# A change to a kernel

A Trainium2 kernel in raw Bass. Each change is traced through the code before it is run; then its result is given, and at the end why.

## The inputs

From the reference program:

~~~python
D_MODEL = 1024
BATCH = 1
SEQ = 256
DEPTH = 1
D_MIX = D_MODEL
D_MLSTM = D_MIX // 2
D_DIFF = D_MIX - D_MLSTM
ML_HEADS = 4
ML_HD = D_MLSTM // ML_HEADS
CONV_W = 4
CHUNK = 128
DA_HEADS = 4
DA_VD = D_DIFF // DA_HEADS
DA_QD = DA_VD // 2
Q_BLOCK = 128
REL_BUCKETS = 32
REL_MAX_DIST = 128
N_GROUPS = 4
EXP_PER_GROUP = 8
N_EXPERTS = N_GROUPS * EXP_PER_GROUP
TOP_K_FINE = 2
D_FF_EXP = 512
EPS = 1e-6
SUBLN_EPS = 1e-5
IN_COLS = 3 * D_MLSTM + 3 * D_DIFF
DEPTH_2 = 2
PLE_DIM = 256
D_FF = 2816
ROPE_THETA = 10000.0
RET_THETA = 10000.0
N_NORMS = 7
A_HEADS = 4
A_DK = 128
A_DV = 128
A_CHUNK = 64
B_Q_HEADS = 8
B_KV_HEADS = 2
B_HEAD_DIM = 64
B_WINDOW = 128
B_BLOCK = 128
C_HEADS = 4
C_DK = 256
C_DV = 512
C_CHUNK = 128
N_EVEN = (DEPTH_2 + 1) // 2
N_ODD = DEPTH_2 // 2
A_KW = A_HEADS * A_DK
A_VW = A_HEADS * A_DV
B_QW = B_Q_HEADS * B_HEAD_DIM
B_KW = B_KV_HEADS * B_HEAD_DIM
EVEN_IN = 2 * A_KW + 2 * A_VW + B_QW + 2 * B_KW
EVEN_OUT = A_VW + B_QW
C_KW = C_HEADS * C_DK
def setup_inputs(seed=0):
    out = dict(first_inputs(seed))
    for name, value in second_inputs(seed + 1).items():
        if name != "x":
            out[name + "_2"] = value
    return out
def setup_inputs(seed=0):
    import zlib
    import numpy as np
    out = dict(_drawn_inputs(seed))
    spreads = {}
    factors = {'b_rg': 3.401,
     'b_re': 3.521,
     'hgrn_lb_2': 6.872,
     'conv_b': 5.058,
     'm_norm_g': 3.312,
     'm_skip': 12.664,
     'da_norm_g': 2.976,
     'norm2_g': 2.815}
    for name, (base, spread) in spreads.items():
        noise = np.random.default_rng([zlib.crc32(name.encode()), seed]).standard_normal(out[name].shape)
        drawn = base * np.exp(spread * noise) if base else spread * noise
        out[name] = __import__('jax').numpy.asarray(drawn.astype(out[name].dtype))
    for name, factor in factors.items():
        out[name] = (out[name] * factor).astype(out[name].dtype)
    return out
~~~

## The kernel

This version passes the check below. Parts that the changes do not touch are left out, as marked.

~~~python
from contextlib import ExitStack
import numpy as np
import concourse.bass as bass
from concourse import mybir
ALU = mybir.AluOpType
ACT = mybir.ActivationFunctionType
F32 = mybir.dt.float32
F32R = mybir.dt.float32r
I32 = mybir.dt.int32
AX = mybir.AxisListType.X
P = 128
T = 256
NT = T // P
D = 1024
KC = D // P
UNIT = 2048
RING = 6
# ... lines 18 to 20 left out
E = 32
CAP = 64
ROUNDS = T // CAP
# ... lines 24 to 29 left out
COLS = {}
def _table(entries):
    parts, at = [], 0
# ... lines 33 to 48 left out
        ("slot", np.tile(np.arange(CAP) - BIG, 2)[None, :] * np.ones((P, 1))),
# ... lines 50 to 81 left out
def two_block_kernel(nc, a, out):
# ... lines 83 to 86 left out
    with ctx:
# ... lines 88 to 90 left out
        def sig(name):
            if name not in signals:
                signals[name] = ctx.enter_context(nc.semaphore(name))
            return signals[name]
# ... lines 95 to 102 left out
        arena_at = (nc.sbuf_base + 31) // 32 * 32
        arena = sb("arena", [P, 12288])
        scr = sb("scr", [P, 2048])
# ... lines 106 to 112 left out
        acc = ctx.enter_context(nc.psum_tensor("acc", [P, 4, 512], F32))
        pw = ctx.enter_context(nc.psum_tensor("pw", [P, 4, 512], F32))
        def two(ap):
            return ap.rearrange("p (c t) -> p c t", c=2)
        def cst(name):
            c0, n = COLS[name]
            if name in ALWAYS_NAMES:
                return cA[:, c0:c0 + n]
            return cB[:, c0:c0 + n]
        ident = cst("ident")
# ... lines 123 to 131 left out
        a_row, nm_row, mx_row = (scr[0:NH, k * T:(k + 1) * T] for k in range(3))
# ... lines 133 to 137 left out
        dlog = [a_.rearrange("p (c j) -> p c j", c=2) for a_ in (scr[:, 0:768], arena[:, 8192:8960])]
        dmix, dmixT = scr[:, 768:1152], scr[:, 1152:1536]
        btile = gb[:, :].rearrange("p (h j) -> p h j", h=NH)
        gbias = sm[:, 0:2]
        lamq = sm[:, 2:6]
        relb = sm[:, 6:10]
# ... lines 144 to 157 stand in the diff
        h2 = arena[:, 4096:6144].rearrange("p (t k f) -> p t k f", t=NT, k=KC)
# ... lines 159 to 165 stand in the diff
        qb, kb = arena[:, 3072:4096], arena[:, 4096:4352]
        ia = arena[:, 4352:5376].rearrange("p (t n) -> p t n", t=NT)
        vb = arena[:, 5376:5632].rearrange("p (t n) -> p t n", t=NT)
        qr, kr = arena[:, 5632:6656], arena[:, 6656:7168]
        kd, bsum, eb, ks = (arena[:, 7680 + 1024 * k:8704 + 1024 * k] for k in range(4))
        oh = bsum.rearrange("p (t h d) -> p t h d", t=NT, h=NH)
        swl = [scr[:, 384 * k:384 * (k + 1)] for k in range(2)]
        swt = [scr[:, 768 + 384 * k:768 + 384 * (k + 1)] for k in range(2)]
# ... lines 174 to 176 left out
        ratt = [scr[:, 1280 + 384 * k:1664 + 384 * k] for k in range(2)]
        rope = ((arena[:, 7168:7424], arena[:, 7680:7936], arena[:, 7168:7424], arena[:, 7424:7680]),
                (scr[:, 512:768], scr[:, 768:1024], scr[:, 0:256], scr[:, 256:512]))
        trig_in = (arena[:, 7936:8192], scr[:, 1024:1280])
# ... lines 181 to 186 left out
        def cols_unit(w, c0):
            return w[:, c0:c0 + 256].rearrange("(k p) n -> p k n", p=P)
        def rows_unit(w, k0):
            return w[k0 * P:(k0 + 2) * P, :].rearrange("(k p) n -> p k n", p=P)
        block = ctx.enter_context(nc.Block())
        FIRST_ORDER = (0, 1, 2, 3, 6, 8, 10, 7, 9, 11, 4, 5)
# ... lines 193 to 198 stand in the diff
        for l in range(2):
            for name, count in (("ffn1", 33), ("mix_in", 11 if l == 0 else 24), ("mix_out", 4 if l == 0 else 8),
                                ("ffn2", 33), ("ple_proj", 1), ("ple_gate", 4)):
                UB[(l, name)] = n
                n += count
        def norm_col(l, n, c):
            k = (l * 7 + n) * KC + c
# ... lines 206 to 212 left out
            def more(self, name, n=1):
                self.seen[name] = self.seen.get(name, 0) + n
                self.eng.wait_ge(sig(name), self.seen[name])
# ... lines 216 to 218 left out
        def _(sp):
            w = Waits(sp)
            def load(ep, u, src, it=0, shape="p k n -> p (k n)"):
                sp.wait_ge(sig(f"{ep}_used"), it * RING + (u + 1))
                if not isinstance(it, int):
                    sp.wait_ge(sig("x_loaded"), 16)
                slot = u % RING
                k = src.shape[1]
                dst = raw[:, slot, :].rearrange("p (k n) -> p k n", k=k)
                sp.dma_start(dst[:, :, 0:src.shape[2]], src).then_inc(sig(f"{ep}_landed{slot}"), 16)
# ... lines 229 to 237 left out
            def expert_unit(n, x, dst_slot=None, landed="m_landed"):
# ... lines 239 to 245 left out
                slot = M_SLOT[n] if dst_slot is None else dst_slot
# ... lines 247 to 251 left out
            for n in range(8):
                sp.wait_ge(sig("a_used"), RING + last_on[M_SLOT[n] % RING] + 1)
                expert_unit(n, of_pair(n))
            sp.wait_ge(sig("a_used"), RING + NA)
# ... lines 256 to 268 left out
            nr = sp.value_load(nrounds_i[0:1, 0:1], min_val=0, max_val=ROUNDS - 1)
            with sp.If(nr > 0):
                with sp.Fori(0, nr) as r:
                    with sp.Fori(0, PAIRS) as q:
                        for n in range(PU):
                            sp.wait_ge(sig("m_used"), r * (PAIRS * PU) + q * PU + ((PAIRS - 1) * PU + n + 1))
# ... lines 275 to 279 left out
            for u in range(2):
                sp.wait_ge(sig("m_used"), nr * (PAIRS * PU) + ((PAIRS - 1) * PU + M_SLOT.index(u) + 1))
                sp.wait_ge(sig("x_loaded"), 16)
                sp.dma_start(raw[:, u, :].rearrange("p (k n) -> p k n", k=KC), cols_unit(w1, u * FF)).then_inc(sig(f"b_landed{u}"), 16)
# ... lines 284 to 311 left out
            for t in range(NT):
                for half in range(2):
                    sp.wait_ge(sig("out_ready"), 2 * t + half + 1)
                    part = slice(half * 512, (half + 1) * 512)
                    sp.dma_start(out_v[:, t, part], x[:, t, part]).then_inc(sig("out_stored"), 16)
            sp.wait_ge(sig("out_stored"), 64)
        @block.gpsimd
        def _(pool):
# ... lines 320 to 341 left out
            small(gbias[0:NH, :], bass.AP(a["b_mgate"].tensor, 0, [[1, NH], [NH, 2]]), "mweights")
            small(lamq[0:64, :], bass.AP(a["lambda_qk"].tensor, 0, [[1, 64], [64, 4]]), "mweights")
# ... lines 344 to 348 left out
            small(btile, bass.AP(scratch_dram.tensor, 0, [[1, P], [384, NH], [1, T]]), "btile")
            w.more("btile_used")
            gain(a["norm2_g"], 0)
            small(wr[:, :, 0:4], a["w_rg"][0].rearrange("(p c) g -> p c g", c=KC), "router")
            small(wr[:, :, 4:36], a["w_re"][0].rearrange("(p c) g j -> p c (g j)", c=KC), "router")
            small(br[:, 0:4], bass.AP(a["b_rg"].tensor, 0, [[0, P], [1, 4]]), "router")
# ... lines 355 to 360 stand in the diff
                gain(a["norm_g_2"], (l * 7 + 1) * D)
                if l == 0:
                    pos_dst = arena[:, 7168:7424].bitcast(I32)
                else:
                    pos_dst = scr[:, 512:768].bitcast(I32)
                w.more("pos_space")
                small(pos_dst, bass.AP(a["positions_2"].tensor, 0, [[0, P], [1, T]]), "pos")
                if l == 0:
                    small(sinks, bass.AP(a["attn_sinks_2"].tensor, 0, [[0, P], [1, 8]]), "pos")
# ... lines 370 to 372 left out
                gain(a["norm_g_2"], (l * 7 + 3) * D)
                if l == 1:
                    for b in range(8):
                        w.more("out_high")
                        c = (2 * b + 8) % 16
                        pool.tensor_tensor(al[:, c:c + 2, :], two(go[:, b * 512:(b + 1) * 512]),
                                           rd[:, c:c + 2, :], ALU.subtract).then_inc(sig("act_ready"), 1)
                w.more("gain_free")
                gain(a["norm_g_2"], (l * 7 + 5) * D)
# ... lines 382 to 386 left out
        def _(pe):
            w = Waits(pe)
            def mm(out, lhs, rhs, start=True, stop=True):
                return pe.matmul(out, lhs, rhs, start=start, stop=stop, skip_group_check=True)
# ... lines 391 to 468 left out
            pe.sem_inc(sig("a_used"), RING)
# ... lines 470 to 477 left out
            for t in range(NT):
                w.more("xn_ready")
                for c in range(KC):
                    last = pe.transpose(pw[:, c // 2, (c % 2) * T + t * P:(c % 2) * T + (t + 1) * P],
                                        xn[:, t, c * P:(c + 1) * P], ident)
                    if t == 0 and c == KC - 1:
                        w.more("gain_rows", 32)
                        pe.transpose(acc[:, 2, 0:P], vrow[:, 0:P], ident).then_inc(sig("gains_turned"), 1)
# ... lines 486 to 543 left out
            pe.transpose(acc[:, 0, 0:P], vrow[:, P:2 * P], ident).then_inc(sig("rows_turned"), 1)
# ... lines 545 to 548 left out
            mm(acc[0:NH, 3, 0:384], relb[0:33, :], cst("buckets")[0:33, :]).then_inc(sig("psum_for_dve"), 1)
# ... lines 550 to 567 left out
            mm(acc[:, 1, 16:18], cst("mask3")[0:64, P:2 * P], sm[0:64, 88:90]).then_inc(sig("psum_for_act"), 1)
# ... lines 569 to 574 left out
            mm(acc[0:NH, 0, T:2 * T], ident[0:2 * NH, NH:2 * NH], both_gates).then_inc(sig("psum_for_dve"), 1)
# ... lines 576 to 629 left out
            pe.wait_ge(sig("a_used"), NA + RING)
            keep_clock(17, pw[:, 3, :])
            turn_tokens(lambda t, c: h2[:, t, c, :], "h2_ready", 2)
            w.more("h2T", 4)
            w.more("router", 64)
            for t in range(NT):
                for c in range(KC):
                    last = mm(acc[:, 0, t * 36:(t + 1) * 36], h2T[:, c, t * P:(t + 1) * P], wr[:, c, :], c == 0, c == KC - 1)
            last.then_inc(sig("psum_for_dve"), 1)
            keep_clock(22, pw[:, 3, :])
            w.more("masks")
            ones = cst("mask3")[:, P:2 * P]
            mm(acc[:, 1, 0:32], cst("before"), masks[:, 0, :])
            mm(acc[:, 1, 32:64], cst("before"), masks[:, 1, :], True, False)
# ... lines 644 to 670 stand in the diff
                        if k % 4 == 3:
                            last.then_inc(sig("m_used"), 1)
            def turn_gated(e):
                for c in range(4):
                    last = pe.transpose(pw[:, GU_BANK[e], c * P:(c + 1) * P], gu[:, c:512:4], ident)
                last.then_inc(sig("gu_turned"), 1)
            def down(i):
                for j in range(2):
                    for e in range(2):
                        landed(8 + 2 * j + e, i)
                    for cc in range(2):
                        c = 2 * j + cc
# ... lines 683 to 743 stand in the diff
                for t in range(NT):
                    keep_clock(idle[t], acc[:, 0, :] if t else pw[:, 3, :])
                    w.more("diag_ready")
                    for c in range(KC):
# ... lines 748 to 799 left out
            def even():
# ... lines 801 to 815 left out
                def logits(s):
# ... lines 817 to 820 left out
                    for h in (2 * s, 2 * s + 1):
                        rows_ = slice(64 * (h % 2), 64 * (h % 2) + 64)
# ... lines 823 to 967 left out
        def _(act):
# ... lines 969 to 998 left out
            act.activation(sm[:, 13:14], sm[:, 11:12], ACT.Sqrt, scale=1.0 / D, bias=sm[:, 168:169]).then_inc(sig("rms_ready"), 1)
            split("a", 0)
            w.more("gains_turned")
            act.activation(vcol[:, 0:P], acc[:, 2, 0:P], ACT.Copy).then_inc(sig("vcol"), 1)
            w.more("vcol")
            highs(lambda c: vcol[:, 112 + c:113 + c], KC)
            def evac_in(p):
# ... lines 1006 to 1010 left out
                elif u < 10:
                    act.activation(pF[:, u * 512:(u + 1) * 512], src, ACT.Copy).then_inc(sig("proj_evac"), 1)
                else:
                    act.activation(vd[:, :, (u - 10) * 256:(u - 9) * 256], src.rearrange("p (t n) -> p t n", t=NT),
                                   ACT.Copy).then_inc(sig("proj_evac"), 1)
            def num_copy(h):
# ... lines 1017 to 1019 left out
                act.activation(sm[:, 32:40].rearrange("p (t h) -> p t h", t=NT)[:, :, h:h + 1], src[:, :, P:P + 1],
                               ACT.Copy).then_inc(sig("den_copied"), 1)
                w.more("den_copied")
                act.activation(ob[:, :, h, :], src[:, :, 0:P], ACT.Copy).then_inc(sig("heads_copied"), 1)
# ... lines 1024 to 1032 left out
            def diff_copies(h):
                w.more("weights_turned_psum")
                turned = acc[:, 0, :] if h < 3 else pw[:, 2, :]
                act.activation(dmixT, turned[:, 0:384], ACT.Copy).then_inc(sig("weights_turned"), 1)
                w.more("heads_ready")
                b = acc[:, 1, (h % 2) * T:(h % 2 + 1) * T] if h < 3 else pw[:, 3, 0:T]
                act.activation(ob2[:, :, h, :], b.rearrange("p (t d) -> p t d", t=NT), ACT.Copy).then_inc(sig("heads_copied"), 1)
            def gated_highs(heads):
                for h in heads:
                    w.more("head_gated")
                    act.activation(ah[:, 8 + h, :], arena[:, F_C + h * T:F_C + (h + 1) * T], ACT.Copy).then_inc(sig("high"), 1)
            w.passed("first_tile")
            for p in range(1, 7):
                split("a", p)
                if p == 6:
                    w.more("qk_psum")
                    act.activation(qm.rearrange("p (b n) -> p b n", b=2), acc[:, 0:2, :], ACT.Copy).then_inc(sig("qm"), 1)
                if p >= 2:
                    evac_in(p - 2)
                if p == 3:
                    w.more("rows_turned")
                    act.activation(vcol[:, P:2 * P], acc[:, 0, 0:P], ACT.Copy).then_inc(sig("vcol"), 1)
# ... lines 1055 to 1059 left out
            act.activation(both_gates, acc[0:2 * NH, 0, 0:T], ACT.Copy).then_inc(sig("gates_copied"), 1)
# ... lines 1061 to 1063 left out
            act.activation(vt1[:, :, :, 0:P], acc[:, 2:4, :].rearrange("p t (h d) -> p t h d", h=NH), ACT.Copy).then_inc(sig("vt1"), 1)
            w.more("dve_result")
            act.activation(scr[0:NH, 1024:1280], scr[0:NH, 1280:1536], ACT.Exp, scale=-1.0).then_inc(sig("gate_exp"), 1)
            w.more("gate_exp")
            act.activation(scr[0:NH, 1280:1536], scr[0:NH, 1024:1280], ACT.Ln, bias=1.0).then_inc(sig("act_result"), 1)
            evac_in(5)
            w.more("psum_for_act")
            act.activation(gb[:, :].rearrange("p (b n) -> p b n", b=2), pw[:, 2:4, :], ACT.Copy).then_inc(sig("bias_ready"), 1)
# ... lines 1072 to 1112 left out
            for h in range(NH):
                act.activation(ah[:, 12 + h, :], pw[:, h // 2, (h % 2) * T:(h % 2 + 1) * T], ACT.Copy,
# ... lines 1115 to 1117 left out
            def sum_root(t, factor=1.0):
                w.more("sum_ready")
                act.activation(sm[:, 12 + t:13 + t], sm[:, 10 + t:11 + t], ACT.Sqrt, scale=factor / D,
                               bias=eps_col(factor)).then_inc(sig("rms_ready"), 1)
            def square_x(t, to=junk):
                for half in range(2):
                    w.more("x_new")
                    part = slice(half * 512, (half + 1) * 512)
                    act.activation(to[:, t, part], x[:, t, part], ACT.Square,
                                   accum_out=sm[:, 152 + 2 * t + half:153 + 2 * t + half]).then_inc(sig("squares"), 1)
                sum_root(t)
            sqrt_table()
            for t in range(NT):
                square_x(t, junk1)
# ... lines 1132 to 1164 stand in the diff
            for t in range(NT):
                square_x(t)
            for t in range(NT):
                square_x(t)
            split("b", 1)
# ... lines 1170 to 1172 left out
            def norm_in(col):
                highs(col, KC)
            def ffn(l, n, idx):
                u0, done = UB[(l, f"ffn{n}")], idx * FB
                norm_in(lambda c: norm_col(l, 4 * (n - 1), c))
                def activate(par, it, b):
                    act.wait_ge(sig("ff_gate"), it * 2 + (done + b + 1))
                    g = scr[:, par * 512:(par + 1) * 512]
                    act.activation(g, g, ACT.Silu).then_inc(sig("ff_silu"), 1)
                    act.wait_ge(sig("ff_hid"), it * 2 + (done + b + 1))
                    act.activation(ah[:, 8 + 2 * par:10 + 2 * par, :],
                                   two(scr[:, 1024 + par * 512:1536 + par * 512]), ACT.Copy).then_inc(sig("ff_high"), 1)
# ... lines 1185 to 1199 left out
                if n == 2:
                    w.more("p_turned")
                    act.activation(ah[:, 12:14, :], two(pw[:, 0, :]), ACT.Copy).then_inc(sig("high"), 1)
                ahead(u0 + 35, 1)
                residual_rms(u0 + 32, 4.0, n == 1)
            def residual_rms(u, factor, normed=True):
                sqrt_table()
                for t in range(NT):
# ... lines 1208 to 1211 left out
                    for half in range(2):
                        if half == 1:
                            w.more("gained")
                        act.activation(junk[:, t, half * 512:(half + 1) * 512], acc[:, 2 * t + half, :], ACT.Square,
                                       accum_out=sm[:, 152 + 2 * t + half:153 + 2 * t + half]).then_inc(sig("squares"), 1)
# ... lines 1217 to 1219 left out
            def gated_rms(u, normed):
                for t in range(NT):
# ... lines 1222 to 1226 left out
                    for half in range(2):
                        act.activation(sg[:, t, half * 512:(half + 1) * 512], acc[:, 2 * t + half, :], ACT.Sigmoid).then_inc(sig("ple_gate"), 1)
                    sqrt_table()
                    for half in range(2):
                        w.more("ple_y")
                        act.activation(junk[:, t, half * 512:(half + 1) * 512], sg[:, t, half * 512:(half + 1) * 512], ACT.Square,
                                       accum_out=sm[:, 152 + 2 * t + half:153 + 2 * t + half]).then_inc(sig("squares"), 1)
# ... lines 1234 to 1241 left out
            def ple(l):
# ... lines 1243 to 1245 left out
                act.activation(pp[:, 0, :].rearrange("p (b n) -> p b n", b=2), pw[:, 0:2, :], ACT.Copy).then_inc(sig("pp_ready"), 1)
                used("b", v0)
                act.activation(pp[:, 1, 0:512], pw[:, 2, :], ACT.Copy).then_inc(sig("pp_ready"), 1)
# ... lines 1249 to 1254 left out
            def even():
# ... lines 1256 to 1260 left out
                def evac(p):
# ... lines 1262 to 1267 left out
                    elif j == 10:
                        act.activation(kb, src[:, 0:T], ACT.Copy).then_inc(sig("kb"), 1)
                        w.more("kb")
                        ins = act.activation(vb, src[:, T:2 * T].rearrange("p (t n) -> p t n", t=NT), ACT.Copy)
                    else:
                        c0 = j * 512 if j < 4 else (j - 2) * 512
# ... lines 1274 to 1284 left out
                def weights_copied(s):
                    for h in (2 * s, 2 * s + 1):
                        w.more("weights_turned_psum")
                        act.activation(swt[h % 2], acc[:, h % 2, 0:384], ACT.Copy).then_inc(sig("weights_turned"), 1)
                o0 = UB[(0, "mix_out")]
                for p in range(3, 11):
# ... lines 1291 to 1297 left out
                    if p == 9:
# ... lines 1299 to 1303 left out
                        act.activation(sm[:, 136:152].unsqueeze(2), b16[:, :, 63:64], ACT.Exp).then_inc(sig("act_result"), 1)
# ... lines 1305 to 1334 left out
            def odd():
# ... lines 1336 to 1338 left out
                def evac(j):
# ... lines 1340 to 1345 left out
                    else:
                        c0 = j * 512 if j < 8 else 8192 + (j - 16) * 512
# ... lines 1348 to 1391 left out
        def _(dve):
# ... lines 1393 to 1590 left out
            def gated(heads):
                for h in heads:
                    dve.tensor_tensor(y_of(h), y_of(h), pF[:, F_Z + h * T:F_Z + (h + 1) * T], ALU.mult).then_inc(sig("head_gated"), 1)
                for h in heads:
                    w.more("high")
                    dve.tensor_tensor(al[:, 8 + h, :], y_of(h), rd[:, 8 + h, :], ALU.subtract).then_inc(sig("act_ready"), 1)
# ... lines 1597 to 1616 left out
            for h in range(NH):
                if h % 2 == 0:
                    w.more("high", 2)
                dve.scalar_tensor_tensor(al[:, 12 + h, :], pw[:, h // 2, (h % 2) * T:(h % 2 + 1) * T], sm[:, 93:94],
                                         rd[:, 12 + h, :], ALU.mult, ALU.subtract).then_inc(sig("act_ready"), 1)
            dve.memset(rt[:, 72:84], 0.0).then_inc(sig("dve_step"), 1)
            dve.memset(pos_all, 0.0).then_inc(sig("dve_step"), 1)
            dve.memset(gate_all, 0.0).then_inc(sig("dve_step"), 1)
# ... lines 1625 to 1635 left out
            for t in range(NT):
                if t == 0:
                    w.more("first_tile")
                else:
                    dve.wait_ge(sig("a_used"), NA + RING)
# ... lines 1641 to 1645 left out
                dve.scalar_tensor_tensor(h2[:, t, :, :].rearrange("p k f -> p f k"), x[:, t, :].rearrange("p (f k) -> p f k", k=KC), sm[:, 14 + t:15 + t],
                                         gb[:, :].rearrange("p (f k) -> p f k", k=KC), ALU.mult, ALU.mult).then_inc(sig("h2_ready"), 1)
# ... lines 1648 to 1672 left out
            for t in range(NT):
                dve.tensor_tensor(prod[:, t * 32:(t + 1) * 32].rearrange("p (g j) -> p g j", g=4), le[:, t, :].rearrange("p (g j) -> p g j", g=4),
                                  ghot[:, t, :].unsqueeze(2).broadcast_to([P, 4, 8]), ALU.mult).then_inc(sig("dve_step"), 1)
# ... lines 1676 to 1683 left out
            then(dve.tensor_tensor(rt[:, 82:84], top2, top1, ALU.subtract))
            dve.sem_inc(sig("dve_result"), 1)
            def in_group(val, dst):
                for t in range(NT):
                    g4 = ghot[:, t, :].unsqueeze(2).broadcast_to([P, 4, 8])
                    dve.tensor_tensor(dst[:, t, 0:32].rearrange("p (g j) -> p g j", g=4), g4,
                                      val[:, t, :].unsqueeze(1).broadcast_to([P, 4, 8]), ALU.mult).then_inc(sig("dve_step"), 1)
# ... lines 1691 to 1700 left out
            then(dve.tensor_tensor(rt[:, 230:232], rt[:, 230:232], rt[:, 228:230], ALU.mult))
            then(dve.tensor_tensor(rt[:, 232:234], rt[:, 230:232], rt[:, 82:84], ALU.mult))
            w.more("psum_for_dve")
            for t in range(NT):
# ... lines 1705 to 1714 stand in the diff
            then(dve.tensor_tensor(hot1, hot1, hot2, ALU.add))
            in_group(hot1, gate_all)
            for r in range(1, ROUNDS):
                dve.tensor_scalar(pos_all[:, :, r * 32:(r + 1) * 32], pos_all[:, :, 0:32], -float(r * CAP), None, ALU.add).then_inc(sig("dve_step"), 1)
                dve.tensor_copy(gate_all[:, :, r * 32:(r + 1) * 32], gate_all[:, :, 0:32]).then_inc(sig("dve_step"), 1)
                dve.tensor_scalar(rt[:, 256 + r:257 + r], rt[:, 256:257], r * CAP + 0.5, None, ALU.is_gt).then_inc(sig("dve_step"), 1)
            w.more("dve_step", 3 * (ROUNDS - 1))
# ... lines 1722 to 1753 stand in the diff
                dve.tensor_scalar(diag[:, t, :], ident, sm[:, 14 + t:15 + t], None, ALU.mult).then_inc(sig("diag_ready"), 1)
            for t in range(NT):
                dve.wait_ge(sig("scattered"), t + 1)
                for h, xh in halves(t):
                    dve.tensor_tensor(xh, xh, acc[:, 2 * t + h, :], ALU.add).then_inc(sig("x_new"), 1)
# ... lines 1759 to 1782 left out
            def add_normed(u, normed=True):
                w.more("gain_loaded", 16)
                for t in range(NT):
                    if t == 0:
                        w.more("first_tile")
                    else:
                        dve.wait_ge(sig("b_used"), u + 1 + RING)
                    dve.tensor_tensor(scr[:, t * D + 512:(t + 1) * D], acc[:, 2 * t + 1, :], gb[:, 512:D], ALU.mult).then_inc(sig("gained"), 1)
                    w.more("squares")
                    dve.tensor_tensor(scr[:, t * D:t * D + 512], acc[:, 2 * t, :], gb[:, 0:512], ALU.mult).then_inc(sig("dve_step"), 1)
# ... lines 1793 to 1805 left out
            def add_gated(normed):
                w.passed("first_tile")
                w.more("gain_loaded", 16)
                for t in range(NT):
                    for h in range(2):
                        part = slice(h * 512, (h + 1) * 512)
                        w.more("ple_gate")
                        dve.tensor_tensor(sg[:, t, part], sg[:, t, part], pp[:, t, part], ALU.mult).then_inc(sig("ple_y"), 1)
                    w.more("ple_y", 2)
                    for h in range(2):
                        part = slice(h * 512, (h + 1) * 512)
                        dve.tensor_tensor(scr[:, t * D + h * 512:t * D + (h + 1) * 512], sg[:, t, part], gb[:, part], ALU.mult).then_inc(sig("dve_step"), 1)
# ... lines 1818 to 1830 left out
            def ffn(l, n, idx):
# ... lines 1832 to 1835 left out
                def activate(par, it, b):
                    hb = scr[:, 1024 + par * 512:1536 + par * 512]
                    g = scr[:, par * 512:(par + 1) * 512]
                    dve.wait_ge(sig("b_used"), it * 6 + (u0 + (3 * b if b else 1) + RING))
                    dve.reduce_sum(two(g), pw[:, 0:2, :].rearrange("p m (h t) -> p m t h", h=2), AX).then_inc(sig("ff_gate"), 1)
                    dve.wait_ge(sig("b_used"), it * 6 + (u0 + (3 * b + 1 if b else 2) + RING))
# ... lines 1842 to 1846 left out
                    dve.tensor_tensor(al[:, 8 + 2 * par:10 + 2 * par, :], two(hb),
                                      rd[:, 8 + 2 * par:10 + 2 * par, :], ALU.subtract).then_inc(sig("ff_ready"), 1)
# ... lines 1849 to 1862 left out
                if n == 2:
                    w.more("high")
                    dve.tensor_tensor(al[:, 12:14, :], two(pw[:, 0, :]),
                                      rd[:, 12:14, :], ALU.subtract).then_inc(sig("act_ready"), 1)
                add_normed(u0 + 32, n == 1)
            def ple(l):
                v0 = UB[(l, "ple_proj")]
                dve.sem_inc(sig("x_ready"), 1)
                dve.wait_ge(sig("b_used"), v0 + 1 + RING)
                dve.tensor_copy(pp[:, 1, 512:D], pw[:, 3, :]).then_inc(sig("pp_late"), 1)
# ... lines 1873 to 2117 left out
~~~

## The check

Each version is built for the chip and then run in the instruction-level simulator with its race detector on. The run must end, and the outputs must be finite and agree with the reference within bounds. A version can fail by a data race, a semaphore race, a deadlock, NaN or inf, wrong values, a read of memory that it has not written, or a refusal by the build. The simulator fills memory that was never written with NaN and refuses most reads of bytes that still belong to an earlier tile. The race detector takes semaphore waits and drains, with what follows from them, as order. Queue order serves between TensorE's matmuls and transposes, except in the row-tile case below; on another engine it does not order a compute instruction's write after an earlier compute instruction's read, whatever the distance. It also counts as data races, when nothing orders them, two engines on one PSUM bank and 32-partition quadrant, reads included; two matmuls from different row tiles of one tiling mode into one bank and quadrant; and two Pool instructions in which different Q7 cores both read or both write the same 16 partitions, the cores being counted from each operand's start partition. A wait on an engine's compute instruction covers its earlier compute instructions. Most reads of SBUF or PSUM bytes last written under another tensor's name are refused, padding included.

## Change 1, to the kernel above

~~~diff
--- before.py
+++ after.py
@@ -144,14 +144,14 @@
         brow = arena[:, 11368:11752]
         gu = arena[:, 0:512]
         hid = arena[:, 512:1024].rearrange("p (e c s) -> p e c s", e=2, c=4)
-        sel = arena[:, 1536:1792].rearrange("p (t e s) -> p t e s", t=NT, e=2)
+        sel = nc.alloc_sbuf_tensor_at("sel", [P, NT, 4 * CAP], F32R, offset=arena_at + 4 * 9728)
         gate_now = arena[:, 1792:1796].rearrange("p (t e) -> p t e", t=NT)
         selT = nc.alloc_sbuf_tensor_at("selT", [P, T], F32R, offset=arena_at + 4 * 2048)
         y_hi = nc.alloc_sbuf_tensor_at("y_hi", [P, D], F32R, offset=arena_at + 4 * 6144)
         y_lo = nc.alloc_sbuf_tensor_at("y_lo", [P, D], F32R, offset=arena_at + 4 * 7168)
         slot_gate = sm[:, 56:57]
-        gate_all = arena[:, 2560:2820].rearrange("p (t e) -> p t e", t=NT)
-        pos_all = arena[:, 2820:3080].rearrange("p (t e) -> p t e", t=NT)
+        gate_all = arena[:, 2304:2568].rearrange("p (t e) -> p t e", t=NT)
+        pos_all = arena[:, 2568:2832].rearrange("p (t e) -> p t e", t=NT)
         wr = arena[:, 3080:3368].rearrange("p (c g) -> p c g", g=36)
         br = arena[:, 3368:3404]
         rt = arena[:, 3404:4096]
@@ -159,7 +159,11 @@
         h2T = arena[:, 6144:8192].rearrange("p (c t) -> p c t", c=KC)
         masks = rt[:, 264:328].rearrange("p (t e) -> p t e", t=NT)
         silu_s = arena[:, 8192:8448].rearrange("p (c s) -> p c s", c=4)
-        xg = arena[:, 8704:9728].rearrange("p (k s) -> p k s", k=KC)
+        xg = scr[:, :].rearrange("p (k s) -> p k s", k=KC)
+        h2_hi = nc.alloc_sbuf_tensor_at("h2_hi", [P, NT, D], F32R, offset=arena_at + 4 * 10240)
+        h2_lo = nc.alloc_sbuf_tensor_at("h2_lo", [P, NT, D], F32R, offset=arena_at + 4 * 4096)
+        def pair_sel(t, j):
+            return sel[:, t, 2 * CAP * j:2 * CAP * (j + 1)].bitcast(F32)
         zr = ctx.enter_context(nc.sbuf_tensor("zr", [P, P], F32R))
         sinks = sm[:, 160:168]
         qs, fk, ga = arena[:, 0:1024], arena[:, 1024:2048], arena[:, 2048:3072]
@@ -193,6 +197,7 @@
         EVEN_ORDER = (8, 9, 10, 2, 3, 0, 1, 4, 5, 6, 7)
         NA = 16
         PAIRS = E // 2
+        QUADS = E // 4
         PU = 2 * RING
         M_SLOT = [4, 5, 10, 11, 0, 6, 1, 7, 2, 8, 3, 9]
         UB, n = {}, 0
@@ -355,6 +360,10 @@
             small(br[:, 4:36], bass.AP(a["b_re"].tensor, 0, [[0, P], [1, 32]]), "router")
             w.more("gain_free")
             gain(a["normf_g"], 0)
+            for t in range(NT):
+                w.more("h2_high")
+                pool.tensor_tensor(h2_lo[:, t, :], h2[:, t, :, :].rearrange("p k f -> p (k f)"),
+                                   h2_hi[:, t, :].bitcast(F32), ALU.subtract).then_inc(sig("h2_low"), 1)
             small(cB[:, :], a["consts_second"], "consts")
             for l in range(2):
                 w.more("gain_free")
@@ -644,27 +653,29 @@
             mm(acc[:, 1, 32:64], ones, masks[:, 0, :], False, True)
             mm(acc[:, 1, 64:96], ones, masks[:, 0, :], True, False)
             mm(acc[:, 1, 64:96], ones, masks[:, 1, :], False, True).then_inc(sig("psum_for_dve"), 1)
-            def gather(half):
-                for k in range(4):
+            def gather(part):
+                for kk in range(2):
+                    k = 2 * part + kk
                     for t in range(NT):
-                        last = mm(pw[:, 2 + half, k * P:(k + 1) * P], h2[:, t, 4 * half + k, :],
-                                  sel[:, t, :, :].rearrange("p e s -> p (e s)"), t == 0, t == 1)
-                last.then_inc(sig(("gathered_low", "gathered")[half]), 1)
+                        for h, rows_ in enumerate((h2_hi, h2_lo)):
+                            last = mm(pw[:, 2 + part % 2, kk * T:(kk + 1) * T], rows_[:, t, k * P:(k + 1) * P],
+                                      sel[:, t, :], t == 0 and h == 0, t == 1 and h == 1)
+                last.then_inc(sig("gathered"), 1)
             GU_BANK = (2, 0)
             def landed(n, i):
                 if n < 8:
                     pe.wait_ge(sig(f"m_landed{n}"), i * 16 + 16)
-                elif isinstance(i, int):
+                elif isinstance(i, int) and i == 0:
                     pe.wait_ge(sig(f"e_landed{n}"), 16)
                 else:
                     pe.wait_ge(sig(f"m_landed{n}"), i * 16)
-            def gate_up(e, i):
+            def gate_up(e, i, j):
                 for k in range(KC):
                     n = 4 * e + 2 * (k // 4)
                     if k % 4 == 0:
                         landed(n, i)
                         landed(n + 1, i)
-                    xk = xg[:, k, e * CAP:(e + 1) * CAP]
+                    xk = xg[:, k, (2 * j + e) * CAP:(2 * j + e + 1) * CAP]
                     for gu_ in range(2):
                         wt = mring[:, M_SLOT[n + gu_], (k % 4) * 512:(k % 4 + 1) * 512]
                         last = mm(pw[CAP * gu_:CAP * (gu_ + 1), GU_BANK[e], :], xk, wt, k == 0, k == KC - 1)
@@ -683,61 +694,86 @@
                         for half in range(2):
                             for e in range(2):
                                 n = 8 + 2 * j + e
-                                slot = 2 * RING + n - 8 if isinstance(i, int) else M_SLOT[n]
+                                slot = 2 * RING + n - 8 if isinstance(i, int) and i == 0 else M_SLOT[n]
                                 wt = mring[:, slot, cc * D + half * 512:cc * D + (half + 1) * 512]
                                 last = mm(pw[CAP * e:CAP * (e + 1), 1 - half, :], hid[:, e, c, :], wt, c == 0, c == 3)
                                 if cc == 1 and half == 1:
                                     last.then_inc(sig("m_used"), 1)
-            def scatter(final=False):
+            def scatter(t, final=False):
+                for half in range(2):
+                    for y in (y_hi, y_lo):
+                        last = mm(acc[:, 2 * t + half, :], selT[:, t * P:(t + 1) * P], y[:, half * 512:(half + 1) * 512], False, False)
+                if final:
+                    last.then_inc(sig("scattered"), 1)
+            def slots_turned(i, j):
+                pe.wait_ge(sig("gate_now"), i + 1)
                 for t in range(NT):
-                    for half in range(2):
-                        for y in (y_hi, y_lo):
-                            last = mm(acc[:, 2 * t + half, :], selT[:, t * P:(t + 1) * P], y[:, half * 512:(half + 1) * 512], False, False)
-                    if final:
-                        last.then_inc(sig("scattered"), 1)
-            def slots_turned(i):
-                pe.wait_ge(sig("gate_now"), i + 1)
-                pe.wait_ge(sig("sel_ready"), i + 1)
+                    pe.transpose(pw[:, 3, t * P:(t + 1) * P], pair_sel(t, j), ident)
                 for t in range(NT):
-                    pe.transpose(pw[:, 3, t * P:(t + 1) * P], sel[:, t, :, :].rearrange("p e s -> p (e s)"), ident)
-                for t in range(NT):
-                    last = mm(pw[:, 3, T:T + 2], sel[:, t, :, :].rearrange("p e s -> p (e s)"), gate_now[:, t, :], t == 0, t == 1)
+                    last = mm(pw[:, 3, T:T + 2], pair_sel(t, j), gate_now[:, t, :], t == 0, t == 1)
                 last.then_inc(sig("selT_psum"), 1)
-            def pair(i):
-                pe.wait_ge(sig("xg_ready"), i * 2 + 2)
-                gate_up(0, i)
-                if not isinstance(i, int):
-                    pe.wait_ge(sig("y_ready"), i * 2)
-                    scatter()
-                pe.wait_ge(sig("gu_ready"), i * 2 + 1)
+            def quad(z):
+                a_, b_ = z * 2, z * 2 + 1
+                behind = not isinstance(z, int)
+                pe.wait_ge(sig("xg_low"), z * 2 + 2)
+                pe.wait_ge(sig("xg_high"), z * 2 + 2)
+                gate_up(0, a_, 0)
+                if behind:
+                    pe.wait_ge(sig("y_ready"), a_ * 2)
+                    scatter(0)
+                pe.wait_ge(sig("gu_ready"), a_ * 2 + 1)
                 turn_gated(0)
-                slots_turned(i)
-                gate_up(1, i)
-                pe.wait_ge(sig("hid_ready"), i * 2 + 1)
-                pe.wait_ge(sig("sel_ready"), i + 2)
+                gate_up(1, a_, 0)
+                if behind:
+                    scatter(1)
+                pe.wait_ge(sig("gu_ready"), a_ * 2 + 2)
+                turn_gated(1)
+                slots_turned(a_, 0)
+                pe.wait_ge(sig("hid_ready"), a_ * 2 + 2)
+                down(a_)
+                gate_up(0, b_, 1)
+                pe.wait_ge(sig("y_ready"), b_ * 2)
+                scatter(0)
+                scatter(1)
+                pe.wait_ge(sig("gu_ready"), b_ * 2 + 1)
+                turn_gated(0)
+                slots_turned(b_, 1)
+                gate_up(1, b_, 1)
+                pe.wait_ge(sig("hid_ready"), b_ * 2 + 1)
+                pe.wait_ge(sig("sel_ready"), z + 2)
                 gather(0)
-                pe.wait_ge(sig("gu_ready"), i * 2 + 2)
+                pe.wait_ge(sig("gu_ready"), b_ * 2 + 2)
                 turn_gated(1)
-                pe.wait_ge(sig("selT_ready"), i + 1)
+                pe.wait_ge(sig("selT_ready"), b_ + 1)
                 gather(1)
-                pe.wait_ge(sig("hid_ready"), i * 2 + 2)
-                down(i)
+                pe.wait_ge(sig("xg_low"), z * 2 + 3)
+                gather(2)
+                pe.wait_ge(sig("xg_high"), z * 2 + 3)
+                gather(3)
+                pe.wait_ge(sig("hid_ready"), b_ * 2 + 2)
+                down(b_)
             zero(acc[:, 2, :])
             zero(acc[:, 3, :])
             w.more("positions_read")
             zero(acc[:, 0, :])
             zero(acc[:, 1, :])
             pe.wait_ge(sig("sel_ready"), 1)
+            w.more("h2_low", 2)
             gather(0)
             gather(1)
+            pe.wait_ge(sig("xg_low"), 1)
+            gather(2)
+            pe.wait_ge(sig("xg_high"), 1)
+            gather(3)
             pe.wait_ge(sig("rounds_ready"), 1)
             nr = pe.value_load(nrounds_i[0:1, 0:1], min_val=0, max_val=ROUNDS - 1)
-            pair(0)
-            with pe.Fori(0, nr * PAIRS + (PAIRS - 1)) as q:
-                pair(q + 1)
+            quad(0)
+            with pe.Fori(0, nr * QUADS + (QUADS - 1)) as q:
+                quad(q + 1)
             pairs = nr * PAIRS + PAIRS
             pe.wait_ge(sig("y_ready"), pairs * 2)
-            scatter(True)
+            for t in range(NT):
+                scatter(t, True)
             pe.wait_ge(sig("m_used"), pairs * PU)
             pe.sem_inc(sig("b_used"), RING)
             def turn_normed(idle=(0, 14)):
@@ -1132,33 +1168,42 @@
             for b in range(4):
                 w.more("turned")
                 act.activation(h2T[:, 2 * b:2 * b + 2, :], pw[:, b, :].rearrange("p (c t) -> p c t", c=2), ACT.Copy).then_inc(sig("h2T"), 1)
+            for t in range(NT):
+                act.activation(h2_hi[:, t, :], h2[:, t, :, :].rearrange("p k f -> p (k f)"), ACT.Copy).then_inc(sig("h2_high"), 1)
             w.more("dve_result")
             act.activation(rt[:, 72:82], rt[:, 72:82], ACT.Exp).then_inc(sig("act_result"), 1)
             w.more("dve_result")
             act.activation(rt[:, 82:84], rt[:, 82:84], ACT.Exp).then_inc(sig("act_result"), 1)
-            xg_low = xg[:, 0:4, :].rearrange("p k s -> p (k s)")
-            act.wait_ge(sig("gathered_low"), 1)
-            act.activation(xg_low, pw[:, 2, :], ACT.Copy).then_inc(sig("xg_ready"), 1)
+            xg_part = [xg[:, 2 * part:2 * part + 2, :].rearrange("p k s -> p (k s)") for part in range(4)]
+            for part in (0, 2):
+                act.wait_ge(sig("gathered"), part + 1)
+                act.activation(xg_part[part], pw[:, 2, :], ACT.Copy).then_inc(sig("xg_low"), 1)
             act.wait_ge(sig("rounds_ready"), 1)
             nr = act.value_load(nrounds_i[0:1, 0:1], min_val=0, max_val=ROUNDS - 1)
             silu_table()
             gate_T = [pw[:, b, :].rearrange("p (c g s) -> p c g s", c=4, g=2)[:, :, 0, :] for b in (2, 0)]
-            def pair(i):
+            def pair(i, z=None):
                 for e in range(2):
                     act.wait_ge(sig("m_used"), i * PU + (4 * e + 4))
                     act.activation(gu, pw[:, (2, 0)[e], :], ACT.Copy).then_inc(sig("gu_ready"), 1)
-                    if e == 1:
-                        act.wait_ge(sig("gathered_low"), i + 2)
-                        act.activation(xg_low, pw[:, 2, :], ACT.Copy).then_inc(sig("xg_ready"), 1)
+                    if e == 1 and z is not None:
+                        act.wait_ge(sig("gathered"), z * 4 + 5)
+                        act.activation(xg_part[0], pw[:, 2, :], ACT.Copy).then_inc(sig("xg_low"), 1)
                     act.wait_ge(sig("gu_turned"), i * 2 + (e + 1))
                     act.activation(silu_s, gate_T[e], ACT.Silu).then_inc(sig("silu"), 1)
+                if z is not None:
+                    act.wait_ge(sig("gathered"), z * 4 + 7)
+                    act.activation(xg_part[2], pw[:, 2, :], ACT.Copy).then_inc(sig("xg_low"), 1)
                 act.wait_ge(sig("selT_ready"), i + 1)
                 act.wait_ge(sig("m_used"), i * PU + PU)
                 for half in range(2):
                     act.activation(y_hi[:, half * 512:(half + 1) * 512], pw[:, 1 - half, :], ACT.Copy, scale=slot_gate).then_inc(sig("y_high"), 1)
-            pair(0)
-            with act.Fori(0, nr * PAIRS + (PAIRS - 1)) as q:
-                pair(q + 1)
+            def quad(z):
+                pair(z * 2)
+                pair(z * 2 + 1, z)
+            quad(0)
+            with act.Fori(0, nr * QUADS + (QUADS - 1)) as q:
+                quad(q + 1)
             act.wait_ge(sig("m_used"), nr * (PAIRS * PU) + PAIRS * PU)
             split("b", 0)
             sqrt_table()
@@ -1705,10 +1750,10 @@
                 dve.scalar_tensor_tensor(pos_all[:, t, 0:32], masks[:, t, :], -BIG, acc[:, 1, t * 32:(t + 1) * 32], ALU.mult, ALU.add).then_inc(sig("dve_step"), 1)
             then(dve.tensor_reduce(rt[:, 256:257], acc[:, 1, 64:96], AX, ALU.max), n=3)
             dve.sem_inc(sig("positions_read"), 1)
-            slots = cst("slot")[:, 0:CAP].unsqueeze(1).unsqueeze(1).broadcast_to([P, NT, 2, CAP])
+            slots = cst("slot")[:, 0:CAP].unsqueeze(1).unsqueeze(1).broadcast_to([P, NT, 4, CAP])
             def one_hot(c0):
-                at = pos_all[:, :, bass.ds(c0, 2)].unsqueeze(3).broadcast_to([P, NT, 2, CAP])
-                dve.tensor_tensor(sel, slots, at, ALU.is_equal).then_inc(sig("sel_ready"), 1)
+                at = pos_all[:, :, bass.ds(c0, 4)].unsqueeze(3).broadcast_to([P, NT, 4, CAP])
+                dve.tensor_tensor(sel[:, :, :].rearrange("p t (e s) -> p t e s", e=4), slots, at, ALU.is_equal).then_inc(sig("sel_ready"), 1)
             one_hot(0)
             then(dve.tensor_tensor(hot1, hot1, wide(rt[:, 230:232], 8), ALU.mult))
             then(dve.tensor_tensor(hot2, hot2, wide(rt[:, 232:234], 8), ALU.mult))
@@ -1722,32 +1767,46 @@
             then(dve.reduce_sum(rt[:, 260:261], rt[:, 257:256 + ROUNDS], AX))
             then(dve.tensor_copy(nrounds_i[0:1, 0:1], rt[0:1, 260:261]))
             dve.sem_inc(sig("rounds_ready"), 1)
-            xg_high = xg[:, 4:8, :].rearrange("p k s -> p (k s)")
+            xg_part = [xg[:, 2 * part:2 * part + 2, :].rearrange("p k s -> p (k s)") for part in range(4)]
             up_T = [pw[:, b, :].rearrange("p (c g s) -> p c g s", c=4, g=2)[:, :, 1, :] for b in (2, 0)]
-            dve.wait_ge(sig("gathered"), 1)
-            dve.tensor_copy(xg_high, pw[:, 3, :]).then_inc(sig("xg_ready"), 1)
+            for part in (1, 3):
+                dve.wait_ge(sig("gathered"), part + 1)
+                dve.tensor_copy(xg_part[part], pw[:, 3, :]).then_inc(sig("xg_high"), 1)
             nr = dve.value_load(nrounds_i[0:1, 0:1], min_val=0, max_val=ROUNDS - 1)
-            def pair(i):
-                dve.tensor_copy(gate_now, gate_all[:, :, bass.ds(i * 2, 2)]).then_inc(sig("gate_now"), 1)
-                dve.wait_ge(sig("silu"), i * 2 + 1)
-                dve.tensor_tensor(hid[:, 0, :, :], silu_s, up_T[0], ALU.mult).then_inc(sig("hid_ready"), 1)
-                dve.wait_ge(sig("selT_psum"), i + 1)
-                one_hot(i * 2 + 2)
+            def slots_read(i):
                 dve.tensor_copy(slot_gate[0:CAP, :], pw[0:CAP, 3, T:T + 1]).then_inc(sig("slot_gate"), 1)
                 dve.tensor_copy(slot_gate[CAP:P, :], pw[CAP:P, 3, T + 1:T + 2]).then_inc(sig("slot_gate"), 1)
                 dve.wait_ge(sig("slot_gate"), i * 2 + 2)
                 dve.tensor_copy(selT[:, :], pw[:, 3, 0:T]).then_inc(sig("selT_ready"), 1)
-                dve.wait_ge(sig("silu"), i * 2 + 2)
-                dve.tensor_tensor(hid[:, 1, :, :], silu_s, up_T[1], ALU.mult).then_inc(sig("hid_ready"), 1)
-                dve.wait_ge(sig("gathered"), i + 2)
-                dve.tensor_copy(xg_high, pw[:, 3, :]).then_inc(sig("xg_ready"), 1)
+            def hidden(i, e):
+                dve.wait_ge(sig("silu"), i * 2 + (e + 1))
+                dve.tensor_tensor(hid[:, e, :, :], silu_s, up_T[e], ALU.mult).then_inc(sig("hid_ready"), 1)
+            def gated_rest(i):
                 for half in range(2):
                     dve.wait_ge(sig("y_high"), i * 2 + (half + 1))
                     dve.scalar_tensor_tensor(y_lo[:, half * 512:(half + 1) * 512], pw[:, 1 - half, :], slot_gate,
                                              y_hi[:, half * 512:(half + 1) * 512].bitcast(F32), ALU.mult, ALU.subtract).then_inc(sig("y_ready"), 1)
-            pair(0)
-            with dve.Fori(0, nr * PAIRS + (PAIRS - 1)) as q:
-                pair(q + 1)
+            def quad(z):
+                a_, b_ = z * 2, z * 2 + 1
+                dve.tensor_copy(gate_now, gate_all[:, :, bass.ds(z * 4, 2)]).then_inc(sig("gate_now"), 1)
+                hidden(a_, 0)
+                hidden(a_, 1)
+                dve.wait_ge(sig("selT_psum"), a_ + 1)
+                slots_read(a_)
+                gated_rest(a_)
+                dve.tensor_copy(gate_now, gate_all[:, :, bass.ds(z * 4 + 2, 2)]).then_inc(sig("gate_now"), 1)
+                hidden(b_, 0)
+                dve.wait_ge(sig("selT_psum"), b_ + 1)
+                one_hot(z * 4 + 4)
+                slots_read(b_)
+                hidden(b_, 1)
+                for part in (1, 3):
+                    dve.wait_ge(sig("gathered"), z * 4 + (5 + part))
+                    dve.tensor_copy(xg_part[part], pw[:, 3, :]).then_inc(sig("xg_high"), 1)
+                gated_rest(b_)
+            quad(0)
+            with dve.Fori(0, nr * QUADS + (QUADS - 1)) as q:
+                quad(q + 1)
             def diagonal(t):
                 sum_halves(t)
                 rstd(t)
~~~

### Trace

1. The diff, in order.
- Buffers: `sel` becomes an F32R tensor at arena columns 9728-10239. `gate_all` moves to 2304-2567 and `pos_all` to 2568-2831, each 132 columns per t. `xg` moves to all of `scr`, `h2_hi` is new at 10240-12287, and `h2_lo` is new at 4096-6143, over `h2`.
- `QUADS` = 8.
- Pool: two subtracts into `h2_lo`, between `h2_high` and `h2_low`.
- PE: `gather` has four parts in pw banks 2 and 3. `landed` and the `down` slot choice test `i == 0`. `gate_up` takes a pair index j. `scatter` works per t. `slots_turned` loses its `sel_ready` wait. `pair` becomes `quad`.
- ACT: `h2_hi` copies, parts 0 and 2 of `xg`, and a `pair` with optional z.
- DVE: one-hot over four experts, parts 1 and 3 of `xg`, and a new `quad` order.

2. Sizes. `sel` ends at 9728 + 512 = 10240, where `h2_hi` starts, and `h2_hi` ends at 12288, the arena's end. `selT` ends at 2304 and `pos_all` at 2832, under `wr` at 3080. `xg` is 8 x 256 = 2048 columns, exactly `scr`. With nr = 3 the last z is 31 and `one_hot(128)` reads columns 128-131 of 132. The four trailing ones come from `memset(pos_all, 0.0)`, so they are written.

3. Does writing `h2_lo` over `h2` destroy something still read? ACT copies `h2_hi` after four `turned` waits, so the transposes have read `h2`. Pool waits once per t on `h2_high` and subtracts element for element. PE waits for `h2_low` 2 before gathering. The DVE `h2_ready` writes come before the transposes. Names agree too: Pool reads `h2` as arena, and PE reads `h2_lo` under its own name. Pool touches SBUF only. Earlier users of 10240-12287, 2304-2559 and `scr` in the mixer stand partly in omitted lines.

4. Are the gather operands legal? `h2_hi`, `h2_lo` and `sel` are all F32R. One group is 256 fp32 columns and two fill a bank. The groups in one bank run one after another, so the second's start flag disturbs no unfinished sum. `pair_sel` bitcasts to F32 for the transpose and for the product with F32 `gate_now`. The one-hot output has three free dims, each input likewise.

5. Initial gathers. Parts 0 and 1 fill banks 2 and 3. `gather(2)` waits for `xg_low` 1 and `gather(3)` for `xg_high` 1. ACT waits for `gathered` 1 and 3, DVE for 2 and 4. The counts then stand at 2 and 2, and `quad(0)` asks for 2 and 2. No cycle.

6. Counts in a quad. `gathered` rises by 4. For z = 0 ACT waits for 5 and 7, DVE for 6 and 8. In a middle trip z = 3, ACT waits for 17 and 19, after 4 + 12 = 16. `sel_ready` for z = 0 is awaited as 2, supplied by `one_hot(4)`, which follows `selT_psum` 2. The last trip still gathers, from rows that match nothing, and nothing reads that `xg`.

7. Weights. For pair 1, an int, `landed(8, 1)` takes the `m_landed` branch at 16 and the slot `M_SLOT[8]`, as a register-valued i would. `m_used` still gets 4 + 4 + 4 = 12 per pair. The SP loops count pairs and agree.

8. PSUM, pair a. Bank 2 is overwritten after `xg_low` 2z+2, bank 3 after `xg_high` 2z+2. Bank 0 in `gate_up(1, a_, 0)` follows `y_ready` 2a, and on the first trip the `h2T` waits. `down(a_)` writes banks 1 and 0 after `hid_ready` 2a+2, so DVE has finished with bank 0.

9. PSUM, pair b. `gate_up(0, b_, 1)` writes bank 2 after the same `hid_ready`. `gate_up(1, b_, 1)` follows `y_ready` 2b. `gather(0)` writes bank 2 after `hid_ready` 2b+1. `gather(1)` follows `selT_ready` b+1. These are ordered.

10. `slot_gate`, `selT` and `gate_now` are single buffers. `slots_read(b_)` waits for `selT_psum` b+1, which PE reaches after `y_ready` 2b and both scatters, so DVE's and ACT's reads of `slot_gate` are over. The second `gate_now` copy follows the `selT_psum` a+1 wait. `gu` for e = 1 is written after ACT has waited for `gu_turned` 2i+1.

11. `silu_s` is a single buffer too, arena 8192-8447. ACT writes it for e = 0 and e = 1; DVE reads it in `hidden(i, 0)` and `hidden(i, 1)`. What holds ACT's second write back until DVE's first read is done? In the removed PE `pair`, `pe.wait_ge(sig("hid_ready"), i * 2 + 1)` stood before `turn_gated(1)`, and ACT waits for that turn through `gu_turned` i*2+2. In pair b it survives: `hid_ready` b*2+1 precedes `gather(0)` and `turn_gated(1)`.

12. Pair a, z = 0. PE runs `gate_up(0)`, waits `gu_ready` 1, `turn_gated(0)`, `gate_up(1)`, waits `gu_ready` 2, `turn_gated(1)`, `slots_turned`, and only then waits `hid_ready` 2. ACT writes `silu_s` (silu = 1), waits `m_used` 8, copies `gu` (gu_ready = 2), waits `gu_turned` 2 and writes `silu_s` again. DVE waits `silu` 1 and reads `silu_s` in `hidden(0, 0)`.

13. Could an indirect path order them? `m_used` 8 comes from PE after weight landings and `gu_ready` 1, none of which needs `hid_ready` 1. `gu_ready` 2 is ACT's own. `gate_now`, awaited in `slots_turned`, precedes `hidden` on DVE and comes after the turn anyway. The `z is not None` gathered wait is skipped, as pair a passes no z. The `silu` increments run from ACT to DVE, never back. In a middle trip `y_ready` 2a covers only the previous pair. Nothing orders ACT's second write after DVE's read of the same 256 columns. The gap recurs in every quad, 8 or more times.

14. Does something fail sooner? The counts close without a deadlock, the new operands look legal, and the mixer-time reuse shows no certain fault. The matmuls between the two Silu instructions may leave enough time for right values, but the detector takes semaphore order, and elapsed time does not supply it.

15. Forecast: a data race on `silu_s` in the first pair of `quad(0)`, ACT's e = 1 Silu write against DVE's e = 0 multiply read, from the `hid_ready` wait that no longer precedes `turn_gated(1)` in pair a. It is present on every schedule and ranks first; the unseen reuse of `scr` and the high arena is only possible trouble.

Verdict before the run: it fails with a data race (chance of passing: 5 in 100).

### Result

The version failed with a data race.

~~~text
RaceCondition: Single-core race (core 0)
WRITE(arena) without proper synchronization with prior op READ(arena) which is DVE instruction #232, but this WRITE is only synchronized with DVE instructions through #230.
Prior Instruction I-9031 : DVE TensorTensor wait:S[silu]>=1 out=[dt.float32@arena_set+512:[[12288, 128], [1, 256]]] in=[dt.float32@arena_set+8192:[[12288, 128], [1, 256]], dt.float32@pw_set+1088:[[2048, 128], [128, 4], [1, 64]]] op=AluOpType.mult  update:S[hid_ready]++1
Current Instruction I-7522 : ACT Activation wait:S[gu_turned]>=2 out=[dt.float32@arena_set+8192:[[12288, 128], [1, 256]]] in=[dt.float32@pw_set:[[2048, 128], [128, 4], [1, 64]], 0, 1, 0] func=ActivationFunctionType.Silu  update:S[silu]++1
~~~

## Why change 1 failed

Another version passed the same check. Against the failing version:

~~~diff
--- before.py
+++ after.py
@@ -727,6 +727,7 @@
                 if behind:
                     scatter(1)
                 pe.wait_ge(sig("gu_ready"), a_ * 2 + 2)
+                pe.wait_ge(sig("hid_ready"), a_ * 2 + 1)
                 turn_gated(1)
                 slots_turned(a_, 0)
                 pe.wait_ge(sig("hid_ready"), a_ * 2 + 2)
~~~

`silu_s` is one buffer, arena columns 8192 to 8447. ACT writes it for e = 0 and again for e = 1, and DVE reads it in `hidden(a_, 0)`. The message names this pair: DVE's multiply waiting `S[silu]>=1`, which reads `arena_set+8192`, and ACT's Silu waiting `S[gu_turned]>=2`, which writes the same 256 columns.

ACT's second write waits for `m_used` 8, which needs nothing from DVE's read, and then for `gu_turned` 2, which PE raises in `turn_gated(1)`. The old `pair` had `pe.wait_ge(sig("hid_ready"), i * 2 + 1)` before that turn. In pair a of the new `quad`, PE waits just before that turn only for `gu_ready` 2, an increment by ACT itself, and asks for `hid_ready` 2 after the turn. No wait therefore carries DVE's read back to ACT; the message says ACT is synchronized with DVE only through #230, while the read is #232.

The repair adds `pe.wait_ge(sig("hid_ready"), a_ * 2 + 1)` before `turn_gated(1)`. DVE's read then precedes the turn, and the turn precedes ACT's write. That cures the race.

The deciding rule, from the check's text, is that semaphore waits count as order. The Trainium skill's architecture overview says engines run in parallel, synchronize only through semaphores, and that unsynced access to the same memory is a real hazard. A chip is thus exposed too, although the matmuls between may usually hide it (not run).

The trace in hindsight. The forecast was right. Step 11 found the lost wait and steps 12 and 13 showed that nothing else orders the pair, for z = 0 and for a middle trip; the message names the same two instructions, the same waits and the same columns.

The recount agrees: `gu_turned` 2 and `silu` 1 at z = 0, `m_used` 8 before the second `gu` copy, 12 per pair, and `gathered` 16 before z = 3 with waits for 17 and 19.

Step 3 rested partly on left-out lines for `scr` and the high arena, step 7 on left-out SP lines, and step 14 guessed at elapsed time. The passing version keeps those placements and counts, so its pass settles the doubts of steps 3 and 7 for the check, though not for a chip; the guess about elapsed time stays untested.

To carry over. When a loop body is reordered or unrolled into two halves, list every wait of the old body and find it in each half; for a single buffer that one engine rewrites and another reads, name the wait that carries the reader's completion back to the writer.
